# A change to a kernel

A Trainium2 kernel in raw Bass. Each change is traced through the code before it is run; then its result is given, and at the end why.

## The inputs

From the reference program:

~~~python
D_MODEL = 1024
BATCH = 1
SEQ = 256
DEPTH = 2
N_MEM = 256
HEAD_DIM = 64
SWA_HEADS = 8
SWA_KV_HEADS = 2
SWA_GROUP = SWA_HEADS // SWA_KV_HEADS
WINDOW = 128
SB_HEADS = 8
SB_BLOCK = 128
HGRN_HEAD_DIM = 128
HGRN_HEADS = D_MODEL // HGRN_HEAD_DIM
HGRN_CHUNK = 32
XA_HEADS = 4
XA_HEAD_DIM = D_MODEL // XA_HEADS
D_FF = 128 * ((8 * D_MODEL // 3 + 127) // 128)
CONV_WIDTH = 3
ROPE_THETA = 10000.0
EPS = 1e-6
N_EVEN = (DEPTH + 1) // 2
N_ODD = DEPTH // 2
SWA_Q_W = SWA_HEADS * HEAD_DIM
SWA_KV_W = SWA_KV_HEADS * HEAD_DIM
SB_W = SB_HEADS * HEAD_DIM
AB_IN = SWA_Q_W + 2 * SWA_KV_W + 3 * SB_W
AB_OUT = SWA_Q_W + SB_W
N_MIXERS = 2
POOL_WINDOWS = (2, 4, 8, 16)
POOL_GROUPS = len(POOL_WINDOWS)
POOL_GROUP_DIM = D_MODEL // POOL_GROUPS
N_HEADS = 16
N_KV_GROUPS = 4
HEADS_PER_GROUP = N_HEADS // N_KV_GROUPS
HEAD_DIM_2 = D_MODEL // N_HEADS
Q_DIM = N_HEADS * HEAD_DIM_2
KV_DIM = N_KV_GROUPS * HEAD_DIM_2
N_BRANCHES = 3
CMP_STRIDE = 16
CMP_BLOCK = 2 * CMP_STRIDE
def setup_inputs(seed=0):
    out = dict(first_inputs(seed))
    for name, value in second_inputs(seed + 1).items():
        if name != "x":
            out[name + "_2"] = value
    return out
def setup_inputs(seed=0):
    import zlib
    import numpy as np
    out = dict(_drawn_inputs(seed))
    spreads = {}
    factors = {'norm_cross': 8.0,
     'norm_mem': 5.31,
     'swa_q_norm': 5.954,
     'swa_k_norm': 7.579,
     'hgrn_o_norm': 3.441,
     'xa_q_norm': 8.0,
     'xa_k_norm': 7.681,
     'nsa_pe_k_2': 23.017,
     'nsa_pe_v_2': 3.737,
     'swa_sinks': 8.0}
    for name, (base, spread) in spreads.items():
        noise = np.random.default_rng([zlib.crc32(name.encode()), seed]).standard_normal(out[name].shape)
        drawn = base * np.exp(spread * noise) if base else spread * noise
        out[name] = __import__('jax').numpy.asarray(drawn.astype(out[name].dtype))
    for name, factor in factors.items():
        out[name] = (out[name] * factor).astype(out[name].dtype)
    return out
~~~

## The kernel

This version passes the check below. Parts that the changes do not touch are left out, as marked.

~~~python
from contextlib import ExitStack
import concourse.bass as bass
import numpy as np
from concourse import mybir
F32 = mybir.dt.float32
F32R = mybir.dt.float32r
I32 = mybir.dt.int32
U32 = mybir.dt.uint32
ALU = mybir.AluOpType
ACT = mybir.ActivationFunctionType
AX = mybir.AxisListType.X
P = 128
# ... lines 13 to 15 left out
BLK = T
# ... lines 17 to 24 left out
HALF = MOE_FF // 2
ALPHA = 4.0 ** 0.25
NCMP = 15
# ... lines 28 to 36 left out
        self.name, self.kind, self.n, self.g, self.e, self.a = name, kind, n, g, e, a
# ... lines 38 to 41 left out
    for layer in range(2):
# ... lines 43 to 51 left out
    for name, kind, n in order:
# ... lines 53 to 61 left out
PHASES, PER_EXPERT, SLOTS = plan()
ARENA = 53184
FIRST = SLOTS - 8 * PER_EXPERT
AHEAD = 3
STREAM = SLOTS + DEPTH
CONST = {}
# ... lines 68 to 73 left out
N_CONST = _at
# ... lines 75 to 84 left out
def build(nc, stream, x_in, mem_in, pos_in, params, consts, stage_consts, w1_in, out):
    ctx = ExitStack()
    with ctx:
# ... lines 88 to 90 left out
        def sb(name, cols, dt=F32):
            at = used[0]
# ... lines 93 to 96 left out
        def over(name, first, cols, dt=F32, skip=0):
            return nc.alloc_sbuf_tensor_at(name, [P, cols], dt, offset=placed[first] + skip * 4)
        def sem(name):
            return ctx.enter_context(nc.semaphore(name))
# ... lines 101 to 110 left out
        const = sb("const", N_CONST)
        par = sb("par", N_PARAM)
        stage = sb("stage", 1024)
        zero = sb("zero", P, F32R)
        small = sb("small", 640)
        idx = sb("idx", 16, U32)
        few = sb("few", 1, I32)
        work = sb("work", 52 * BLK)
        probs_t = over("probs_t", "ahi", 2048)
# ... lines 120 to 125 stand in the diff
        def C(name, a=0, n=None):
            at, size = CONST[name]
            return const[:, at + a:at + (size if n is None else a + n)]
        def R(name, a=0, n=1):
            return par[:, PARAM[name][0] + a:PARAM[name][0] + a + n]
        def W(block, n=1):
            return work[:, block * BLK:(block + n) * BLK]
        def Wc(col, n):
            return work[:, col:col + n]
        def xb(b, n=1):
            return x[:, b * BLK:(b + n) * BLK]
        def banks(b, n=2):
            return ps[:, b:b + n, :].rearrange("p b c -> p (b c)")
        def r3(ap, b):
            return ap.rearrange("p (b c) -> p b c", b=b)
# ... lines 141 to 155 left out
        stage_loaded = sem("stage_loaded")
# ... lines 157 to 160 left out
        zero_ready = sem("zero_ready")
# ... lines 162 to 179 left out
        dup_ready = sem("dup_ready")
        dup_copied = sem("dup_copied")
# ... lines 182 to 188 stand in the diff
        pt_ready = sem("pt_ready")
        pt_copied = sem("pt_copied")
# ... lines 191 to 266 left out
        FEW_TAKE = 24 * BLK
# ... lines 268 to 272 left out
        SWA_U, XA_U, NSA_U = 0, (4, 6), 8
        SWA_O, SB_O, XA_O, NSA_O = 0, 4, (8, 10), 12
        PROBS = [Wc(10752, 1024), Wc(11776, 1024), hf[:, 0:1024]]
        MEAN_BANK = (4, 0, 3, 0)
        STATS = (0, 32, 576)
# ... lines 278 to 281 left out
        CMP_COLS = (20 * BLK, 24 * BLK)
        PCT = (2048, 8192)
# ... lines 284 to 289 stand in the diff
        SB_T = [Wc(4608 + 1024 * i, 1024) for i in range(2)]
        def place(kind, h):
            return h if kind == "xa" else (h % 2) * 2 + h // 2
        def key_tiles(kind, qt):
            return 1 if kind != "xa" and qt == 0 else 2
        def units(kind):
            if kind == "swa":
                return [(g, qt, 0) for g in range(2) for qt in range(2)]
# ... lines 298 to 303 stand in the diff
            if not (isinstance(value, int) and value <= 0):
                eng.wait_ge(s, value)
# ... lines 306 to 318 left out
        def _(sp):
            sp.dma_start(x[:, :], x_in).then_inc(x_loaded, 16)
            sp.dma_start(const[:, :], consts).then_inc(params_loaded, 16)
            sp.dma_start(par[:, :], params).then_inc(params_loaded, 16)
            sp.dma_start(Wc(10752, 256).bitcast(I32), pos_in).then_inc(positions_loaded, 16)
# ... lines 324 to 343 left out
        def _(pool):
            def split_lo(g, e=0, odd=0):
# ... lines 346 to 355 stand in the diff
                def expert(e, odd):
                    for g in range(FIRST + DEPTH, FIRST + DEPTH + PER_EXPERT):
                        split_lo(g, e, odd)
                expert_pairs(pool, expert)
        @block.scalar
        def _(act):
            chain = [0]
            def link(ins):
                chain[0] += 1
                ins.then_inc(act_step, 1)
                act.wait_ge(act_step, chain[0])
# ... lines 367 to 379 left out
            def norm_act(n, count, eps):
                act.wait_ge(sums_ready, n + 1)
                link(nc.scalar.activation(rstd[:, :], ps[:, 7, 0:BLK], ACT.Ln, scale=1.0 / count, bias=eps_ap(eps)))
                nc.scalar.activation(rstd[:, :], rstd[:, :], ACT.Exp, scale=-0.5).then_inc(rstd_ready, 1)
# ... lines 384 to 387 left out
            def softmax_act(kind, u0):
                load_exp()
                us = units(kind)
                for step in range(len(us) + 2):
                    if step < len(us):
                        u = u0 + step
                        act.wait_ge(negmax_ready, u + 1)
# ... lines 395 to 403 stand in the diff
                        u = u0 + step - 2
                        nk = P * key_tiles(kind, us[step - 2][1])
                        act.wait_ge(pt_ready, u + 1)
                        at_least(act, pv_done, u - 1)
                        nc.scalar.activation(r3(PT[u % 2], 4)[:, :, 0:nk], r3(banks(2), 4)[:, :, 0:nk], ACT.Copy).then_inc(pt_copied, 1)
# ... lines 409 to 426 left out
            def silu_gate(ph, s, e=0):
# ... lines 428 to 430 left out
                nc.scalar.activation(Wc(512 * bank, BLK), ps[:, bank, 0:BLK], ACT.Silu).then_inc(gate_act, 1)
# ... lines 432 to 482 left out
            def log_decays():
# ... lines 484 to 486 left out
                for h in range(8):
                    ins = nc.scalar.activation(HG_D[0][:, h * BLK:(h + 1) * BLK], W(8 + h), ACT.Ln,
                                               scale=small[:, 440 + h:441 + h], bias=small[:, 432 + h:433 + h])
# ... lines 490 to 592 left out
            with act.Else():
                def expert(e, odd):
                    for part in range(2):
                        gu, down = PHASES[f"moe_gu{part}"], PHASES[f"moe_down{part}"]
# ... lines 597 to 605 left out
        def _(pe):
# ... lines 607 to 611 left out
            def keep_warm(bank, n):
                for _ in range(n):
                    mm(ps[:, bank, 0:BLK], zero[:, :], zero[:, :].unsqueeze(1).to_broadcast([P, 2, P]), start=True, stop=True)
# ... lines 615 to 632 left out
            def proj_pe(name, h, then=None, idle=0, norm=None):
                ph = PHASES[name]
                for s in range(ph.n):
                    proj_slot(ph, s, h=h, idle=0 if s else idle, norm=None if s else norm)
                    if then is not None and s in then:
                        then[s]()
            def down_slot(ph, s, a0, e=0, odd=0):
# ... lines 640 to 642 left out
                for c in range(2):
                    m = slice((2 * s + c) * BLK, (2 * s + c + 1) * BLK)
                    pe.wait_ge(act_ready, e * (2 * HALF) + (a0 + 2 * s + c + 1))
                    for b in range(NB):
                        w = slice((c * NB + b) * P, (c * NB + b + 1) * P)
                        last = split_mm(ps[:, 3 + b // 2, (b % 2) * BLK:(b % 2 + 1) * BLK], hi[:, w], lo[:, w], ahi[:, m], alo[:, m],
                                        False, False, skip_group_check=True)
                last.then_inc(slot_used, 1)
            def acc_zero(start, stop):
                for b in range(4):
                    last = mm(ps[:, 3 + b, :], zero[:, :], zero[:, :].unsqueeze(1).to_broadcast([P, 4, P]), start=start, stop=stop,
                              skip_group_check=True)
                return last
            def sums_pe(src, bank, wait):
# ... lines 657 to 663 left out
            def layer_norm_pe(i, wait, idle):
# ... lines 665 to 667 left out
            def ffn_pe(layer, h, norm, idle):
                at_least(pe, acc_drained, QUARTERS * layer)
                for i in range(4):
# ... lines 671 to 676 left out
                    else:
                        if i == 1:
                            acc_zero(True, False)
                        for s in range(ph.n):
                            down_slot(ph, s, a0)
                acc_zero(False, True).then_inc(acc_ready, 1)
            def turn(dst, src):
# ... lines 684 to 712 stand in the diff
                            for kt in range(key_tiles(kind, us[step - 2][1])):
                                n = h * 2 + kt
                                last = turn(ps[:, 2 + n // 4, (n % 4) * P:(n % 4 + 1) * P],
                                            PROBS[u % 3][:, h * 256 + kt * P:h * 256 + (kt + 1) * P])
                        last.then_inc(pt_ready, 1)
                    if step >= 3:
                        u = u0 + step - 3
# ... lines 720 to 731 stand in the diff
                                for eb in range(2):
                                    n = 2 * h + eb
                                    for kt in range(2):
# ... lines 735 to 750 stand in the diff
                proj_pe(f"kv{layer}", h, idle=22, then={1: lambda: norm_pe(layer * 4 + 2)})
                def turn_values():
                    pe.wait_ge(banks_drained, PHASES[f"kv{layer}"].e + PHASES[f"kv{layer}"].n)
# ... lines 754 to 772 left out
                keep_warm(4, 20)
                pe.wait_ge(heads_ready, 2 + layer)
                softmax_pe("xa", XA_U[layer], XA_O[layer],
# ... lines 776 to 782 stand in the diff
            def swa_sums():
                pe.wait_ge(head_sq, 1)
# ... lines 785 to 798 left out
            pe.wait_ge(banks_drained, PHASES["ab_in"].e + PHASES["ab_in"].n)
            for tt in range(2):
                turn(ps[:, 4, tt * P:(tt + 1) * P], W(5)[:, tt * P:(tt + 1) * P])
                for b in range(4):
                    last = turn(ps[:, 5 + tt, b * P:(b + 1) * P], W(14 + b)[:, tt * P:(tt + 1) * P])
# ... lines 804 to 809 stand in the diff
                       lambda g, h, kt, br: Wc(9472 + kt * P + g * 64, 64))
            pe.wait_ge(o_drained, 4)
            for st in range(6):
# ... lines 813 to 833 left out
                if st >= 2:
# ... lines 835 to 838 left out
                    at_least(pe, o_drained, o - 1)
# ... lines 840 to 906 left out
            ph = PHASES["pool"]
            wait_lo(pe, ph.g)
# ... lines 909 to 915 stand in the diff
                        w = slice(((g * 2 + b) * 2 + c) * P, ((g * 2 + b) * 2 + c + 1) * P)
                        m = slice((2 * g + c) * BLK, (2 * g + c + 1) * BLK)
# ... lines 918 to 964 left out
            mm(ps[:, 3, 0:60], C("rot"), small[:, 288:348], start=True, stop=True).then_inc(cmp_rot, 1)
            keep_warm(7, 8)
            pe.wait_ge(cmp_roped, 1)
            for qt in range(2):
                for h in range(16):
                    g, rows = h // 4, slice(64 * (h % 2), 64 * (h % 2) + 64)
                    at = (qt * 8 + h // 2) * NCMP
# ... lines 972 to 988 left out
            for n in range(4):
                for h in range(8):
                    head = (n // 2) * 8 + h
                    last = turn(ps[0:NCMP, 2 * n + h // 4, (h % 4) * P:(h % 4 + 1) * P],
                                Wc(10240 + ((head % 2) * 16 + (n % 2) * 8 + head // 2) * NCMP, NCMP))
# ... lines 994 to 999 stand in the diff
                       lambda g, h, kt, br: Wc(7168 + 512 * br + kt * 256 + g * 64, 64),
                       cmp=lambda g, h, qt: (rstd[0:NCMP, g * 64:(g + 1) * 64],
                                             Wc(PCT[g // 2] + ((g % 2) * 4 + h) * 256 + qt * P, P)[0:NCMP, :]))
            proj_pe("nsa_out", 16)
            layer_norm_pe(2, lambda c: pe.wait_ge(banks_drained, PHASES["nsa_out"].e + c + 1), 20)
            pe.wait_ge(rstd_ready, 11)
            keep_warm(7, 24)
            for b in range(NB):
                if b % 2 == 0:
                    pe.wait_ge(x_ready, QUARTERS * 2 + b // 2 + 1)
                mm(ps[0:8, 0, 0:BLK], R("router", b * 8, 8), xb(b), start=(b == 0), stop=(b == NB - 1)).then_inc(logits_t, 1)
            keep_warm(7, 4)
            pe.wait_ge(logits_kept, 1)
            for tt in range(2):
                last = nc.tensor.transpose(ps[:, 1, tt * 8:(tt + 1) * 8], W(50)[0:8, tt * P:(tt + 1) * P], C("ident")[0:8, 0:8])
            last.then_inc(logits_ps, 1)
            for tt in range(2):
                for c in range(NB):
                    last = turn(ps[:, 3 + 2 * tt + c // 4, (c % 4) * P:(c % 4 + 1) * P], x[:, c * BLK + tt * P:c * BLK + (tt + 1) * P])
            last.then_inc(x_turned, 1)
# ... lines 1020 to 1037 left out
            def few_gu(gu, s, e, j):
# ... lines 1039 to 1042 left out
                for c in range(NB):
                    at = slice(c * P, (c + 1) * P)
# ... lines 1045 to 1069 left out
            def few_expert(e):
                pe.wait_ge(gathered, e + 1)
                for part in range(2):
                    gu, down = PHASES[f"moe_gu{part}"], PHASES[f"moe_down{part}"]
# ... lines 1074 to 1128 left out
        def _(dve):
# ... lines 1130 to 1136 left out
            def link(ins):
                step(ins)
                sync()
            def split_lo(g, e=0, odd=0):
                dve.wait_ge(hi_ready, e * PER_EXPERT + (g + 1))
                V.tensor_tensor(wlo[g % RAWS][:, :], raw[g % RAWS][:, :], whi[hi_at(g, odd)][:, :].bitcast(F32),
                                ALU.subtract).then_inc(lo_ready[g % RAWS], 1)
# ... lines 1144 to 1146 left out
            def proj_copy(name, b0, then=None):
                ph = PHASES[name]
                for s in range(ph.n):
                    drain(ph, s, lambda bank, s: V.tensor_copy(Wc(s * 512 + b0 * BLK, 512), ps[:, bank, :]))
                    if then is not None and s in then:
                        then[s]()
                    split_lo(ph.g + s + AHEAD)
                dve.wait_ge(banks_drained, ph.e + ph.n)
# ... lines 1155 to 1204 left out
            def layer_norm(i, g_at, last=False):
# ... lines 1206 to 1212 left out
                def scale(c):
# ... lines 1214 to 1223 left out
                if last:
                    staged(scale, shift)
# ... lines 1226 to 1232 stand in the diff
                    if st < len(us):
                        u = u0 + st
# ... lines 1235 to 1253 stand in the diff
                        pr, s0, nk = PROBS[u % 3], STATS[u % 3], P * key_tiles(kind, qt)
                        dve.wait_ge(exp_done, u + 1)
                        if kind == "swa":
                            link(V.tensor_tensor(small[:, s0 + 4:s0 + 8], small[:, s0 + 4:s0 + 8], small[:, s0 + 12:s0 + 16], ALU.add))
                        link(V.reciprocal(small[:, s0 + 16:s0 + 20], small[:, s0 + 4:s0 + 8]))
                        if kind == "nsa":
                            at = 64 + qt * 48 + g * 12
                            coef = small[:, s0 + 16:s0 + 20].rearrange("p (par j) -> p par j", par=2)
                            link(V.tensor_tensor(coef, coef, small[:, at:at + 12].rearrange(
                                "p (j par b) -> p par j b", j=2, par=2)[:, :, :, br + 1], ALU.mult))
                        for h in range(4):
                            ins = V.tensor_scalar(pr[:, h * 256:h * 256 + nk], pr[:, h * 256:h * 256 + nk],
                                                  small[:, s0 + 16 + h:s0 + 17 + h], None, ALU.mult)
                        ins.then_inc(probs_ready, 1)
                    if st >= 3:
                        u = u0 + st - 3
                        g, qt, br = us[st - 3]
# ... lines 1271 to 1277 stand in the diff
                src = banks(bank)[:, 0:n * width].rearrange("p (b c) -> p b c", b=n)
                link(V.tensor_copy(view(hh), src))
                V.tensor_tensor(view(hl), src, view(hh).bitcast(F32), ALU.subtract).then_inc(o_drained, 1)
            def conv_ffn(layer, l, alpha):
                conv = l is not None
                for i in range(4):
# ... lines 1284 to 1289 left out
                    for s in range(ph.n):
# ... lines 1291 to 1294 left out
                        if conv:
# ... lines 1296 to 1300 left out
                            for tap in (1, 2):
# ... lines 1302 to 1307 left out
                                    if (tap, b) != (2, 1):
                                        step(ins)
# ... lines 1310 to 1319 stand in the diff
                        split_act(s, f)
                dve.wait_ge(acc_ready, layer + 1)
                for c in range(QUARTERS + 1):
                    if c < QUARTERS:
                        V.scalar_tensor_tensor(out=xs(c), in0=xs(c), scalar=alpha, in1=ps[:, 3 + c, :], op0=ALU.mult,
                                               op1=ALU.add).then_inc(acc_drained, 1)
# ... lines 1326 to 1329 left out
            def split_act(s, f):
                at = slice(s * BLK, (s + 1) * BLK)
                link(V.tensor_copy(ahi[:, at], f))
                V.tensor_tensor(alo[:, at], f, ahi[:, at].bitcast(F32), ALU.subtract).then_inc(act_ready, 1)
            def xa(layer, before):
# ... lines 1335 to 1360 left out
                def keep_values():
                    dve.wait_ge(v_turned, 2 + layer)
                    V.tensor_copy(W(24, 8), banks(4, 4)).then_inc(v_copied, 1)
# ... lines 1364 to 1368 left out
                        scale_heads(range(4), 0, "xa_k", 46, 1)
                proj_copy(f"q{layer}", 16, {s: lambda s=s: after_slot(s) for s in range(4)})
# ... lines 1371 to 1377 stand in the diff
                dve.wait_ge(o_drained, outputs)
                V.memset(small[:, 639:640], 0.0).then_inc(h_ready, QUARTERS)
            def rope(dst, rot_ps, n, cos, sin, tmp):
                wide = lambda t: t.unsqueeze(1).to_broadcast([P, n, t.shape[-1]])
# ... lines 1382 to 1389 stand in the diff
            link(V.tensor_scalar(ang, ang, C("invf"), None, ALU.mult))
            link(V.tensor_scalar(turns, ang, float(1.0 / (2.0 * np.pi)), ROUND, ALU.mult, ALU.add))
# ... lines 1392 to 1404 left out
            def swa_squares():
                dve.wait_ge(banks_drained, 3)
                V.tensor_tensor(W(18, 5), W(0, 5), W(0, 5), ALU.mult).then_inc(head_sq, 1)
            def swa_normed():
                dve.wait_ge(head_rstd, 1)
                step(V.scalar_tensor_tensor(out=W(0, 4), in0=W(0, 4), scalar=R("swa_q"), in1=W(23, 4), op0=ALU.mult, op1=ALU.mult))
                V.scalar_tensor_tensor(out=W(4), in0=W(4), scalar=R("swa_k"), in1=W(27), op0=ALU.mult, op1=ALU.mult).then_inc(rope_in, 1)
            def swa_rope():
# ... lines 1413 to 1415 left out
                dve.wait_ge(sines_ready, 1)
                rope(W(0, 5), banks(3, 3)[:, 0:5 * BLK], 5, W(34), W(33), W(28, 5)).then_inc(heads_ready, 1)
# ... lines 1418 to 1430 stand in the diff
                    dve.wait_ge(z_ready, u + 1)
                    at_least(dve, a_ready, u - 2)
                    V.tensor_tensor(r3(PROBS[u % 3], 2), r3(banks(0), 2), stage[:, 512:1024].unsqueeze(1).to_broadcast([P, 2, 512]),
                                    ALU.add).then_inc(z_masked, 1)
                if 1 <= st < 5:
# ... lines 1436 to 1438 left out
                    V.scalar_tensor_tensor(out=t, in0=z, scalar=0.0, in1=t, op0=ALU.max, op1=ALU.add).then_inc(sp_ready, 1)
                    dve.wait_ge(cs_ready, u + 1)
                    V.tensor_tensor(z, z, banks(2), ALU.subtract).then_inc(d_ready, 1)
# ... lines 1442 to 1453 left out
            V.tensor_tensor(small[:, 408:416], R("lb", 8, 8), small[:, 408:416], ALU.subtract).then_inc(hg_lb, 1)
# ... lines 1455 to 1458 left out
            V.tensor_scalar(small[:, 440:448], small[:, 432:440], -1.0, 1.0, ALU.mult, ALU.add).then_inc(hg_lb_ready, 1)
# ... lines 1460 to 1475 left out
            def decays(k):
# ... lines 1477 to 1484 left out
                else:
                    half = P >> lv
# ... lines 1487 to 1490 left out
            def weigh(k):
                lv, d = HG_ROUNDS[k], HG_D[k % 3]
                half = P >> lv if lv else P
# ... lines 1494 to 1501 left out
            def keep(k):
# ... lines 1503 to 1505 left out
                at = 0 if lv == "diag" else lv
                dve.wait_ge(hg_s, k + 1)
                at_least(dve, hg_a, k)
                mask = stage[:, at * P:(at + 1) * P].bitcast(I32)
# ... lines 1510 to 1570 left out
            for g in range(4):
                if g < 3:
                    dve.wait_ge(pool_ps, g + 1)
                else:
                    dve.wait_ge(slot_used, PHASES["pool"].g + 1)
# ... lines 1576 to 1580 left out
            dve.wait_ge(banks_drained, PHASES["pool"].e + 1)
# ... lines 1582 to 1585 left out
            def cmp_clear():
# ... lines 1587 to 1591 left out
            def cmp_columns():
# ... lines 1593 to 1601 left out
            def nsa_rope(which, turned):
                dve.wait_ge(rope_rot, turned)
                dve.wait_ge(stage_loaded, 64)
                for n in which:
                    ins = rope(W(ROPED[n], 2), ps[:, ROPE_BANK[n], :], 2, stage[:, 512:768], stage[:, 768:1024], rope_tmp[:, 2 * (n % 2) * BLK:2 * (n % 2) * BLK + 2 * BLK])
# ... lines 1607 to 1613 stand in the diff
            dve.wait_ge(cmp_kv, 1)
            step(V.tensor_copy(rstd[0:NCMP, :], ps[0:NCMP, 2, 64:320]))
            V.tensor_copy(small[:, 288:348], ps[:, 2, 0:60]).then_inc(cmp_kv_copied, 1)
            dve.wait_ge(cmp_rot, 1)
            dve.wait_ge(cmp_kv_copied, 1)
            rope(small[:, 288:348], ps[:, 3, 0:60], 4, C("cend_cos"), C("cend_sin"), small[:, 348:408]).then_inc(cmp_roped, 1)
# ... lines 1620 to 1622 left out
            pc = Wc(10240, 480)
            for n in range(4):
                odd, qt = n // 2, n % 2
# ... lines 1626 to 1631 left out
            V.tensor_tensor(rows_of(pc), rows_of(pc), wide(small[:, 512:544]), ALU.subtract).then_inc(cmp_shifted, 1)
# ... lines 1633 to 1636 left out
            for n in range(4):
                odd, qt = n // 2, n % 2
# ... lines 1639 to 1643 left out
            V.tensor_tensor(rows_of(pc), rows_of(pc), wide(small[:, 544:576]), ALU.mult).then_inc(cmp_probs, 1)
            dve.wait_ge(dup_ready, 2)
            V.tensor_copy(W(20, 8), banks(0, 4)).then_inc(dup_copied, 1)
            dve.wait_ge(v_turned, 4)
            V.tensor_copy(W(28, 4), banks(6, 2)).then_inc(v_copied, 1)
            dve.wait_ge(cmp_turned, 1)
            for n in range(4):
                ins = V.tensor_copy(r3(Wc(PCT[n // 2], 2048)[0:NCMP, :], 8)[:, :, (n % 2) * P:(n % 2 + 1) * P],
                                    banks(2 * n)[0:NCMP, :].rearrange("p (h t) -> p h t", h=8))
# ... lines 1653 to 1659 stand in the diff
            layer_norm(2, 16, last=True)
            dve.wait_ge(logits_t, NB)
# ... lines 1662 to 1690 left out
            with dve.If(few_flag(dve)):
                def take_of(n):
                    at, place_at = FEW_TAKE + n * P, 448 + (n % 2) * 8 + n // 2
# ... lines 1694 to 1713 left out
                def few_keep_lo(e, j):
                    at = slice(j % HALF * P, (j % HALF + 1) * P)
                    dve.wait_ge(few_act_hi, e * (2 * HALF) + (j + 1))
                    V.tensor_tensor(alo[:, at], ps[:, 7, 0:P], ahi[:, at].bitcast(F32), ALU.subtract).then_inc(act_ready, 1)
                def add_y(e, r):
                    half = slice(1024 * r, 1024 * (r + 1))
                    dve.wait_ge(spread_out, e * 2 + (r + 1))
                    dve.wait_ge(y_added, e * 2 + (r + 1))
                    V.tensor_tensor(x[:, half], x[:, half], banks(5), ALU.add).then_inc(y_added, 1)
                def few_expert(e):
                    for part in range(2):
                        gu, down = PHASES[f"moe_gu{part}"], PHASES[f"moe_down{part}"]
                        for s in range(gu.n):
                            bank, j = (gu.g + s) % BANKS, part * HALF + s
                            dve.wait_ge(gate_act, e * (2 * HALF) + (gu.a + s + 1))
# ... lines 1729 to 1744 left out
                for c in range(QUARTERS):
                    dve.wait_ge(spread_out, 2 * EXPERTS - 1 + c // 2)
                    V.tensor_tensor(xs(c), xs(c), ps[:, (5, 6, 3, 4)[c], :], ALU.add).then_inc(acc_drained, 1)
            with dve.Else():
                split_h(x)
                dve.wait_ge(x_tokens, 1)
                for tt in range(2):
                    ins = V.tensor_tensor(r3(Wc(tt * 1024, 1024), 8), C("ident").unsqueeze(1).to_broadcast([P, 8, P]),
                                          small[:, 576 + 8 * tt:584 + 8 * tt].unsqueeze(2).to_broadcast([P, 8, P]), ALU.mult)
                    if tt == 0:
                        step(ins)
                ins.then_inc(cw_diag, 1)
                dve.wait_ge(cw_ps, 1)
                cw = W(16, 8)
# ... lines 1759 to 1765 left out
                with dve.Fori(0, EXPERTS) as e:
                    for part in range(2):
                        gu = PHASES[f"moe_gu{part}"]
                        for s in range(gu.n):
# ... lines 1770 to 1772 left out
                            dve.wait_ge(gate_act, e * (2 * HALF) + (gu.a + s + 1))
                            V.tensor_tensor(f, Wc(512 * bank, BLK), ps[:, bank, BLK:2 * BLK], ALU.mult).then_inc(banks_drained, 1)
                            dve.wait_ge(banks_drained, e * (2 * HALF) + (gu.e + s + 1))
# ... lines 1776 to 1778 left out
                for c in range(QUARTERS):
                    V.scalar_tensor_tensor(out=xs(c), in0=xs(c), scalar=ALPHA, in1=ps[:, 3 + c, :], op0=ALU.mult,
                                           op1=ALU.add).then_inc(acc_drained, 1)
# ... lines 1782 to 1808 left out
def _constants():
# ... lines 1810 to 1830 left out
    swa = (k <= q) & (k + P > q)
# ... lines 1832 to 1834 left out
    for lv in range(1, HG_LEVELS + 1):
        half = P >> lv
# ... lines 1837 to 1840 left out
    nsa = np.concatenate([by_query(k <= q), np.cos(ang), np.sin(ang)], 1)
# ... lines 1842 to 1845 left out
    for layer in range(2):
# ... lines 1847 to 1891 left out
~~~

## The check

Each version is built for the chip and then run in the instruction-level simulator with its race detector on. The run must end, and the outputs must be finite and agree with the reference within bounds. A version can fail by a data race, a semaphore race, a deadlock, NaN or inf, wrong values, a read of memory that it has not written, or a refusal by the build. The simulator fills memory that was never written with NaN and refuses most reads of bytes that still belong to an earlier tile.

## Change 1, to the kernel above

~~~diff
--- before.py
+++ after.py
@@ -120,6 +120,8 @@
         hg_values = over("hg_values", "ahi", 2048)
         hg_d0 = over("hg_d0", "ahi", 2048, skip=2048)
         hg_d1 = over("hg_d1", "ahi", 2048, skip=4096)
+        mask_r = over("mask_r", "stage", 512, F32R)
+        ident_r = over("ident_r", "const", P, F32R)
         rope_tmp = over("rope_tmp", "alo", 4 * BLK)
         ps = ctx.enter_context(nc.psum_tensor("ps", [P, 8, 512], F32))
         assert used[0] <= nc.sbuf_base, (used[0], nc.sbuf_base)
@@ -182,7 +184,7 @@
         v_turned = sem("v_turned")
         v_copied = sem("v_copied")
         scores_ready = sem("scores_ready")
-        scores_masked = sem("scores_masked")
+        mask_rounded = sem("mask_rounded")
         negmax_ready = sem("negmax_ready")
         exp_done = sem("exp_done")
         probs_ready = sem("probs_ready")
@@ -284,6 +286,7 @@
         HG_D = [hg_d0[:, :], hg_d1[:, :], hf[:, :]]
         HG_ROUNDS = ["diag", 7, 0, 1, 2, 3, 4, 5, 6]
         HG_OUT = [W((2 * s + 8) if s < 4 else (2 * s - 8 if s < 8 else 2 * s), 2) for s in range(16)]
+        SCORE_BANK = (0, 6)
         halves = lambda t, half: t.rearrange("p (n t) -> p n t", t=2 * half)
         hg_tiles = lambda t: t.rearrange("p (h n t) -> p h n t", h=8, n=2)
         HG_A = W(40, 12).rearrange("p (h n t) -> p h n t", h=8, n=3)
@@ -298,6 +301,10 @@
             if kind == "nsa":
                 return [(g, qt, br) for g in range(4) for qt in range(2) for br in range(2)]
             return [(0, qt, 0) for qt in range(2)]
+        def score_scale(kind):
+            return 256 ** -0.5 if kind == "xa" else 64 ** -0.5
+        def o_bank(kind, o):
+            return 4 * (1 - o % 2) if kind == "xa" else 4 + o % 2
         def hi_at(g, odd=0):
             return (g + odd * PER_EXPERT) % DEPTH
         def at_least(eng, s, value):
@@ -346,10 +353,6 @@
                 pool.wait_ge(hi_ready, e * PER_EXPERT + (g + 1))
                 nc.gpsimd.tensor_tensor(wlo[g % RAWS][:, :], raw[g % RAWS][:, :], whi[hi_at(g, odd)][:, :].bitcast(F32),
                                         ALU.subtract).then_inc(lo_ready[g % RAWS], 1)
-            for ph in PHASES.values():
-                if ph.kind == "gu" and ph.g < FIRST:
-                    for s in range(ph.n):
-                        split_lo(ph.g + s + AHEAD)
             with pool.If(few_flag(pool)):
                 pass
             with pool.Else():
@@ -395,9 +398,10 @@
                         probs, s0, nk = PROBS[u % 3], STATS[u % 3], P * key_tiles(kind, us[step][1])
                         if kind == "swa":
                             nc.scalar.activation(small[:, s0 + 12:s0 + 16], small[:, s0 + 8:s0 + 12], ACT.Exp)
+                        scores = banks(SCORE_BANK[u % 2])
                         for h in range(4):
-                            ins = nc.scalar.activation(probs[:, h * 256:h * 256 + nk], probs[:, h * 256:h * 256 + nk],
-                                                       ACT.Exp, bias=small[:, s0 + h:s0 + h + 1],
+                            ins = nc.scalar.activation(probs[:, h * 256:h * 256 + nk], scores[:, h * 256:h * 256 + nk],
+                                                       ACT.Exp, scale=score_scale(kind), bias=small[:, s0 + h:s0 + h + 1],
                                                        accum_out=small[:, s0 + 4 + h:s0 + 5 + h])
                         ins.then_inc(exp_done, 1)
                     if step >= 2:
@@ -684,29 +688,34 @@
                 return nc.tensor.transpose(dst, src, C("ident"))
             def softmax_pe(kind, u0, o0, q_at, k_at, v_at, cmp=None):
                 us = units(kind)
-                def warm(step, n):
-                    if kind != "xa":
-                        keep_warm(7, n)
-                    elif step < 3:
-                        keep_warm(4, 2 * n)
                 branches = 2 if kind == "nsa" else 1
                 for step in range(len(us) + 3):
                     if step < len(us):
                         u = u0 + step
                         g, qt, br = us[step]
                         nk = P * key_tiles(kind, qt)
-                        if step:
-                            warm(step, 4)
-                        at_least(pe, scores_masked, u)
+                        bank = SCORE_BANK[u % 2]
+                        if step >= 2:
+                            pe.wait_ge(exp_done, u - 1)
+                        if kind == "xa":
+                            keep_warm(4, 8 if step else 0)
+                        else:
+                            m0 = P if kind == "nsa" and qt == 1 else 0
+                            for _ in range(2):
+                                for j in range(2):
+                                    mm(r3(ps[:, bank + j, :], 2)[:, :, m0:nk], ident_r[:, :],
+                                       mask_r[:, qt * 256 + m0:qt * 256 + nk].unsqueeze(1).to_broadcast([P, 2, nk - m0]),
+                                       start=True, stop=False, skip_group_check=True)
                         for h in range(4):
+                            at = place(kind, h)
                             for last_c, (q, kk) in zip((False, True) if kind == "xa" else (True,), zip(q_at(g, h, qt), k_at(g, h, br))):
-                                at = place(kind, h)
-                                last = mm(ps[:, at // 2, (at % 2) * 256:(at % 2) * 256 + nk], q, kk[:, 0:nk],
-                                          start=(not last_c or kind != "xa"), stop=last_c)
+                                last = mm(ps[:, bank + at // 2, (at % 2) * 256:(at % 2) * 256 + nk], q, kk[:, 0:nk],
+                                          start=kind == "xa" and not last_c, stop=last_c, skip_group_check=True)
                         last.then_inc(scores_ready, 1)
                     if 2 <= step <= len(us) + 1:
                         u = u0 + step - 2
-                        warm(step, 4)
+                        if kind == "xa" and step == 2:
+                            keep_warm(4, 8)
                         pe.wait_ge(probs_ready, u + 1)
                         at_least(pe, pt_copied, u)
                         for h in range(4):
@@ -720,12 +729,16 @@
                         g, qt, br = us[step - 3]
                         o = o0 + (step - 3) // branches
                         kts = key_tiles(kind, qt)
-                        warm(step, 4)
                         pe.wait_ge(pt_copied, u + 1)
                         if br == 0:
                             at_least(pe, o_drained, o - 1)
-                        bank = 4 + 2 * (o % 2)
+                        bank = o_bank(kind, o)
                         pt = PT[u % 2]
+                        out_at = lambda h: ps[64 * (h % 2):64 * (h % 2) + 64, bank, (h // 2) * P:(h // 2 + 1) * P]
+                        if cmp is not None and br == 0:
+                            for h in range(4):
+                                vc, pc = cmp(g, h, qt)
+                                mm(out_at(h), vc, pc, start=h < 2, stop=False, skip_group_check=True)
                         for h in range(4):
                             at = 2 * place(kind, h)
                             if kind == "xa":
@@ -735,16 +748,9 @@
                                         last = mm(ps[:, bank + n // 4, (n % 4) * P:(n % 4 + 1) * P], v_at(g, h, kt, eb),
                                                   pt[:, (at + kt) * P:(at + kt + 1) * P], start=(kt == 0), stop=(kt == 1))
                                 continue
-                            half = 64 * (h % 2)
-                            dst = ps[half:half + 64, bank, (h // 2) * P:(h // 2 + 1) * P]
-                            fresh = h < 2
-                            if cmp is not None and br == 0:
-                                vc, pc = cmp(g, h, qt)
-                                mm(dst, vc, pc, start=fresh, stop=False, skip_group_check=True)
-                                fresh = False
                             for kt in range(kts):
-                                last = mm(dst, v_at(g, h, kt, br), pt[:, (at + kt) * P:(at + kt + 1) * P],
-                                          start=(fresh and kt == 0 and br == 0), stop=(kt == kts - 1 and br == branches - 1),
+                                last = mm(out_at(h), v_at(g, h, kt, br), pt[:, (at + kt) * P:(at + kt + 1) * P],
+                                          start=(h < 2 and kt == 0 and br == 0 and cmp is None), stop=(kt == kts - 1 and br == branches - 1),
                                           skip_group_check=True)
                         last.then_inc(pv_done, 1)
             def xa_pe(layer, h):
@@ -776,7 +782,8 @@
                            lambda g, h, qt: [W(16 + 2 * h + c)[:, qt * P:(qt + 1) * P] for c in range(2)],
                            lambda g, h, br: [W(2 * h + c) for c in range(2)],
                            lambda g, h, kt, eb: Wc(6144 + kt * 1024 + (2 * h + eb) * P, P))
-                proj_pe(f"o{layer}", h + 2, idle=16)
+                keep_warm(6, 16)
+                proj_pe(f"o{layer}", h + 2)
             pe.wait_ge(params_loaded, 32)
             pe.wait_ge(zero_ready, 1)
             norm_pe(0)
@@ -804,6 +811,7 @@
             last.then_inc(v_turned, 1)
             pe.wait_ge(dup_copied, 1)
             pe.wait_ge(v_copied, 1)
+            pe.wait_ge(mask_rounded, 1)
             softmax_pe("swa", SWA_U, SWA_O,
                        lambda g, h, qt: [W(2 * g + h // 2)[64 * (h % 2):64 * (h % 2) + 64, qt * P:(qt + 1) * P]],
                        lambda g, h, br: [W(35 + g)[64 * (h % 2):64 * (h % 2) + 64, :]],
@@ -909,7 +917,7 @@
             hi, lo = whi[hi_at(ph.g)], wlo[ph.g % RAWS]
             pe.wait_ge(banks_drained, ph.e)
             for g in range(4):
-                keep_warm(7, 16 if g else 24)
+                keep_warm(7, 0 if g else 20)
                 pe.wait_ge(h_ready, QUARTERS * 12 + g + 1)
                 for b in range(2):
                     for c in range(2):
@@ -994,6 +1002,7 @@
             last.then_inc(cmp_turned, 1)
             pe.wait_ge(dup_copied, 2)
             pe.wait_ge(cmp_ready, 1)
+            pe.wait_ge(mask_rounded, 2)
             softmax_pe("nsa", NSA_U, NSA_O,
                        lambda g, h, qt: [W(2 * g + h // 2)[64 * (h % 2):64 * (h % 2) + 64, qt * P:(qt + 1) * P]],
                        lambda g, h, br: [W(20 + 4 * br + g)[64 * (h % 2):64 * (h % 2) + 64, :]],
@@ -1226,7 +1235,7 @@
                     dve.wait_ge(x_ready, QUARTERS * (i + 1))
                 else:
                     staged(scale, shift, hi_of, to_lo(x))
-            def softmax_dve(kind, u0, o0, scale, mask, o_blocks):
+            def softmax_dve(kind, u0, o0, o_blocks):
                 us = units(kind)
                 branches = 2 if kind == "nsa" else 1
                 for st in range(len(us) + 3):
@@ -1235,19 +1244,13 @@
                         g, qt, br = us[st]
                         pr, s0, nk = PROBS[u % 3], STATS[u % 3], P * key_tiles(kind, qt)
                         dve.wait_ge(scores_ready, u + 1)
-                        at_least(dve, pt_ready, u - 2)
-                        if mask is None:
-                            V.tensor_scalar(pr, banks(0), scale, None, ALU.mult).then_inc(scores_masked, 1)
-                        else:
-                            V.scalar_tensor_tensor(out=r3(pr, 4)[:, :, 0:nk], in0=r3(banks(0), 4)[:, :, 0:nk], scalar=scale,
-                                                   in1=mask(qt)[:, 0:nk].unsqueeze(1).to_broadcast([P, 4, nk]),
-                                                   op0=ALU.mult, op1=ALU.add).then_inc(scores_masked, 1)
-                        dve.wait_ge(scores_masked, u + 1)
-                        link(V.tensor_reduce(small[:, s0:s0 + 4], r3(pr, 4)[:, :, 0:nk], AX, ALU.max))
+                        link(V.tensor_reduce(small[:, s0:s0 + 4], r3(banks(SCORE_BANK[u % 2]), 4)[:, :, 0:nk], AX, ALU.max))
                         if kind == "swa":
-                            link(V.tensor_tensor(small[:, s0:s0 + 4], small[:, s0:s0 + 4], R("sinks", 4 * g, 4), ALU.max))
+                            link(V.scalar_tensor_tensor(out=small[:, s0:s0 + 4], in0=small[:, s0:s0 + 4], scalar=score_scale(kind),
+                                                        in1=R("sinks", 4 * g, 4), op0=ALU.mult, op1=ALU.max))
                             link(V.tensor_tensor(small[:, s0 + 8:s0 + 12], R("sinks", 4 * g, 4), small[:, s0:s0 + 4], ALU.subtract))
-                        V.tensor_scalar(small[:, s0:s0 + 4], small[:, s0:s0 + 4], -1.0, None, ALU.mult).then_inc(negmax_ready, 1)
+                        V.tensor_scalar(small[:, s0:s0 + 4], small[:, s0:s0 + 4], -1.0 if kind == "swa" else -score_scale(kind), None,
+                                        ALU.mult).then_inc(negmax_ready, 1)
                     if 1 <= st <= len(us):
                         u = u0 + st - 1
                         g, qt, br = us[st - 1]
@@ -1271,7 +1274,7 @@
                         if br == branches - 1:
                             o = o0 + (st - 3) // branches
                             dve.wait_ge(pv_done, u + 1)
-                            evacuate(o, o_blocks(g), qt * P, 4 + 2 * (o % 2))
+                            evacuate(o, o_blocks(g), qt * P, o_bank(kind, o))
             def evacuate(o, blocks, col, bank, width=P):
                 b0, n = blocks
                 view = lambda t: t[:, :].rearrange("p (b c) -> p b c", b=NB)[:, b0:b0 + n, col:col + width]
@@ -1310,10 +1313,12 @@
                                 if tap == 1:
                                     sync()
                             ins.then_inc(banks_drained, 1)
+                            split_lo(ph.g + s + AHEAD)
                             dve.wait_ge(banks_drained, ph.e + s + 1)
                             dve.wait_ge(gate_act, ph.a + s + 1)
                             link(V.tensor_tensor(f, buf[:, 0:BLK], buf[:, BLK:2 * BLK], ALU.mult))
                         else:
+                            split_lo(ph.g + s + AHEAD)
                             dve.wait_ge(gate_act, ph.a + s + 1)
                             V.tensor_tensor(f, buf[:, 0:BLK], ps[:, bank, BLK:2 * BLK], ALU.mult).then_inc(banks_drained, 1)
                             dve.wait_ge(banks_drained, ph.e + s + 1)
@@ -1371,7 +1376,7 @@
                 scale_heads((0, 1), 16, "xa_q", 42, 2)
                 scale_heads((2, 3), 16, "xa_q", 42, 3).then_inc(heads_ready, 1)
                 dve.wait_ge(heads_ready, 2 + layer)
-                softmax_dve("xa", XA_U[layer], XA_O[layer], 256 ** -0.5, None, lambda g: (0, 8))
+                softmax_dve("xa", XA_U[layer], XA_O[layer], lambda g: (0, 8))
                 attention_whole(XA_O[layer] + 2)
                 proj_add(f"o{layer}", square=True)
             def attention_whole(outputs):
@@ -1382,8 +1387,12 @@
                 link(V.tensor_tensor(r3(tmp, n), r3(rot_ps, n), wide(sin), ALU.mult))
                 link(V.tensor_tensor(r3(dst, n), r3(dst, n), wide(cos), ALU.mult))
                 return V.tensor_tensor(dst, dst, tmp, ALU.add)
-            V.memset(zero[:, :].bitcast(F32), 0.0).then_inc(zero_ready, 1)
+            V.memset(zero[:, :].bitcast(F32), 0.0)
             dve.wait_ge(params_loaded, 32)
+            V.tensor_copy(ident_r[:, :], C("ident")).then_inc(zero_ready, 1)
+            def round_mask(loads):
+                dve.wait_ge(stage_loaded, 16 * loads)
+                V.tensor_copy(mask_r[:, :], stage[:, 0:512]).then_inc(mask_rounded, 1)
             dve.wait_ge(positions_loaded, 16)
             ang, turns, pos = W(43), W(44), W(42)
             link(V.tensor_copy(ang, pos.bitcast(I32)))
@@ -1418,13 +1427,13 @@
             def swa_keys_copied():
                 dve.wait_ge(dup_ready, 1)
                 V.tensor_copy(W(35, 2), ps[:, 3, :]).then_inc(dup_copied, 1)
-            proj_copy("ab_in", 0, {2: swa_squares, 4: swa_normed, 6: swa_rope, 8: swa_keys_copied})
+            proj_copy("ab_in", 0, {1: lambda: round_mask(1), 2: swa_squares, 4: swa_normed, 6: swa_rope, 8: swa_keys_copied})
             step(V.tensor_scalar(W(6, 4), W(6, 4), 64 ** -0.5, None, ALU.mult))
             dve.wait_ge(v_turned, 1)
             step(V.tensor_copy(W(37), ps[:, 4, 0:256]))
             V.tensor_copy(W(38, 4), banks(5)).then_inc(v_copied, 1)
             dve.wait_ge(stage_loaded, 16)
-            softmax_dve("swa", SWA_U, SWA_O, 64 ** -0.5, lambda qt: stage[:, qt * 256:(qt + 1) * 256], lambda g: (2 * g, 2))
+            softmax_dve("swa", SWA_U, SWA_O, lambda g: (2 * g, 2))
             for st in range(6):
                 if st < 4:
                     u = st
@@ -1607,7 +1616,7 @@
                     if n < 5:
                         step(ins)
                 return ins
-            proj_copy("nsa_in", 0, {1: cmp_clear, 7: cmp_columns, 8: lambda: nsa_rope(range(4), 2)})
+            proj_copy("nsa_in", 0, {0: lambda: round_mask(4), 1: cmp_clear, 7: cmp_columns, 8: lambda: nsa_rope(range(4), 2)})
             dve.wait_ge(cmp_hidden, 1)
             V.tensor_copy(small[:, 280:282], ps[:, 7, 188:317:128]).then_inc(cmp_bias, 1)
             nsa_rope((4, 5), 3).then_inc(heads_ready, 1)
@@ -1653,7 +1662,7 @@
                 if n < 3:
                     step(ins)
             ins.then_inc(cmp_ready, 1)
-            softmax_dve("nsa", NSA_U, NSA_O, 64 ** -0.5, lambda qt: stage[:, qt * 256:(qt + 1) * 256], lambda g: (2 * g, 2))
+            softmax_dve("nsa", NSA_U, NSA_O, lambda g: (2 * g, 2))
             attention_whole(NSA_O + 8)
             proj_add("nsa_out", ALPHA)
             split_lo(FIRST + AHEAD)
~~~

### Trace

**1.** Hunks in order.
- `mask_r` (512 F32R columns over `stage`) and `ident_r` (P columns over `const`) are added.
- Semaphore `scores_masked` goes and `mask_rounded` comes.
- `SCORE_BANK = (0, 6)`, `score_scale` and `o_bank` are added.
- Pool loses its `split_lo` loop over "gu" phases below FIRST.
- ACT's exp reads PSUM `banks(SCORE_BANK[u % 2])`, with a scale, and writes PROBS.
- PE scores: mask matmuls go first, then scores with start off outside xa, under a wait on `exp_done`. Most warm matmuls go.
- PE outputs move to `o_bank`, and cmp products for all four heads come first.
- xa gets `keep_warm(6, 16)` in place of `idle=16`.
- Two PE waits on `mask_rounded` are added, and the pool warm counts change.
- DVE softmax drops the PSUM-to-PROBS pass, reduces from PSUM, and evacuates from `o_bank`.
- `conv_ffn` gets `split_lo` in both arms.
- `zero_ready` moves to the ident copy, and `round_mask` is hooked into `ab_in` slot 1 and `nsa_in` slot 0.

**2.** Overlays. Is `ident_r` written before it is read? DVE runs `wait_ge(params_loaded, 32)`, which covers both DMAs, then `V.tensor_copy(ident_r[:, :], C("ident")).then_inc(zero_ready, 1)`. PE waits for `zero_ready` 1 before any matmul. The memset of `zero` now has no increment, but it stands ahead of the copy on the strict FIFO DVE queue, and the bytes are disjoint. The copy harms no other constant only if "ident" starts at column 0 of `const`; the CONST table is left out. If it does, the copy is in place and rounds 0 and 1 exactly. The body of `sb` that fills `placed` is also left out.

**3.** `mask_r`. First use: `round_mask(1)` waits for `stage_loaded` 16, copies columns 0:512 in place and raises `mask_rounded` to 1; PE waits for 1 before the swa softmax. Second use: `round_mask(4)` waits for 64, the value `nsa_rope` already needs in slot 8, and PE waits for `mask_rounded` 2. Can the earlier wait hang? In `proj_copy` the hook runs before that slot's `split_lo`, so DVE has split through `nsa_in.g + 2`. ACT's placement of the fourth stage load is left out, so this stays a small risk. Can a stage reload hit PE's mask reads? Those reads precede `scores_ready`, and DVE still reads stage columns 512:1024 in the block after swa. A reload ordered after that block is also ordered after the mask reads. ACT's own wait is left out.

**4.** Mask matmul shapes. swa qt=0: nk=128, m0=0, output [P,2,128], moving `mask_r[:, 0:128]` broadcast to 2. swa qt=1: nk=256, columns 256:512, 512 outputs, one bank. nsa qt=1: m0=128, columns 384:512, output columns 128:256 of each half. Both operands are F32R in SBUF, both written as F32R by DVE, and the output is fp32 PSUM. That is legal in the same form as `keep_warm`.

**5.** Does `for _ in range(2)` add the mask twice? Both passes have `start=True`. The Trainium skill's PSUM page says `first_mm` clears the bits over the whole bank for the written quadrants and overwrites, so the second pass replaces the first. Each mm writes both halves of its bank, so no later start clears a finished half. Scores then run with start off and accumulate where the mask set bits. In nsa qt=1, columns 0:128 have clear bits, so the scores overwrite. Those keys are all at or below the query, so their mask is 0. This closes well.

**6.** Row tiles. Even heads read partitions 0:64 and have `place` 0 and 1, hence `bank`. Odd heads read 64:128 and have `place` 2 and 3, hence `bank+1`. Different row tiles stay in different banks. For xa, the start flag is `not last_c`, the same as before.

**7.** Scaling. Was s·scale + mask, is (s + mask)·scale. An eighth of a large negative mask still gives exp 0; the literal in `by_query` is left out, and an infinity there would give 0·inf in the matmul. ACT computes exp(scale·x + bias). The bias is −scale·max for xa and nsa. In swa, max(scale·max, sink) is formed first and then multiplied by −1.0. The sink difference at s0+8 uses the scaled maximum. The values agree.

**8.** Score bank reuse. u=0 takes banks 0-1, u=1 takes 6-7, and u=2 takes 0-1 after `pe.wait_ge(exp_done, u - 1)` = 1, so exp of unit 0 is done. DVE's reduce of unit 0 came before `negmax_ready`, hence before that exp. Middle, nsa u=15: waits for 14, unit 13 done. Last, u=23: waits for 22, unit 21 done. Steps 0 and 1 have no such wait. swa follows `v_copied`, which covers banks 5-6. nsa follows `cmp_ready`, raised after all banks 0-7 were copied. xa follows `heads_ready`, after DVE's value copies.

**9.** PROBS overwrite. The removed `at_least(dve, pt_ready, u - 2)` guarded three-slot reuse. ACT is now the first writer. At its step for unit u-1 it copied unit u-3 after `act.wait_ge(pt_ready, (u-3)+1)`, which is u-2. For u=3 it has waited for 1; for u=23, for 21. The same guarantee now comes from ACT. In a phase's first units, `negmax_ready` follows DVE and PE work that ends the older uses.

**10.** Output banks. swa and nsa put o in banks 4 and 5 alternately, 256 columns on two partition halves, so one bank suffices. `o_drained >= o - 1` frees the bank of o-2. xa fills two banks: o=8 in 4-5 and o=9 in 0-1. Do banks 0-1 still hold u=4 scores? PE has already waited for `probs_ready` 6, after exp of units 4 and 5. u=6, 7 with o=10, 11 repeat this. xa's `keep_warm(4, ...)` runs only at steps 1 and 2, before o=8 starts at step 3.

**11.** xa tail. `keep_warm(6, 16)` touches bank 6, whose reader was unit 5 or 7, finished by the same `probs_ready`. DVE may still be evacuating banks 0-1. Could the projection write bank 0? It runs with h+2, and `attention_whole` raises `h_ready` only after `o_drained` reaches its count. Dropping `idle=16` removes the early warm matmuls that might have used another bank. The body of `proj_slot` is left out, but its inputs are the evacuated blocks.

**12.** cmp order. h=0 starts on partitions 0:64, h=1 on 64:128, and h=2, 3 use columns 128:256 with clear bits. All later products have start off, since `cmp is None` is false. In swa, h<2 starts at kt 0 and h=2, 3 overwrite clear bits. No later start wipes a partial sum.

**13.** Softmax cycle. PE step 2 needs exp of the phase's first unit, which needs only scores and DVE's first reduce. Transposes of s-2 need `probs_ready` from DVE iteration s-1. pv of s-3 needs ACT's copy at step s-1. DVE iteration s needs scores s, which PE issues at the top of step s. No cycle appears.

**14.** Moved splits. Pool's indices `ph.g + s + AHEAD` match those DVE now uses once per gu slot, so the `lo_ready` totals stay. The wait on `hi_ready` is the same. In the conv arm `banks_drained` is incremented before the split; in the other arm the split comes first. The split there needs `hi_ready` three slots ahead, which follows from `slot_used` if DEPTH is at least 3. The DEPTH in force and ACT's order in these loops are left out. PE's current slot depends on banks released in earlier DVE slots, so no printed line closes a loop. wlo reuse has the guard that Pool's version had.

**15.** PSUM collisions. At one time DVE reduces one score pair, ACT reads the other pair or banks 2-3, PE writes a score pair that is free, banks 2-3 or the current output bank, and DVE evacuates the other output bank. `pt_copied` guards banks 2-3. Dropping `keep_warm(7)` inside the swa and nsa softmax is needed for bank 7 and is done.

**16.** Weighing. No printed line fails. The riskiest access is ACT's direct write to PROBS without DVE's old guard; `act.wait_ge(pt_ready, u + 1)` one step earlier closes it. What remains is unseen: the place of "ident" in `const`, ACT's timing of the stage loads, and ACT's order in the FFN. The forecast is a pass.

Verdict before the run: it passes the check (chance of passing: 81 in 100).

### Result

The version read memory that it had not written, or went out of bounds.

~~~text
RuntimeError: Attempt to read data for sbuf tensor const_72 (id: 30) accessed memory that's potentially conflicting with
  - ident_r_85 (line 98, 
~~~

## Trying a fix

The message, cut after "line 98,", says a read through `const` met bytes that now belong to `ident_r`, the tile placed over `const` by `over`. The change's `V.tensor_copy(ident_r[:, :], C("ident"))` writes P columns there and so takes them over. Afterwards `turn`, the router transpose and the `cw_diag` product still read `C("ident")`, hence `const`. Equal values do not help. Step 2 checked values and order only. That "ident" starts at column 0 is likely but not printed; elsewhere other constants would be hit. The repair tried here sends every later identity read through `ident_r` and places it exactly over "ident". Changing `C` covers all callers and needs no extra space. `mask_r` needs no such mend: printed reads of `stage` columns 0:512 follow a reload.

~~~diff
--- before.py
+++ after.py
@@ -122,5 +122,5 @@
         hg_d1 = over("hg_d1", "ahi", 2048, skip=4096)
         mask_r = over("mask_r", "stage", 512, F32R)
-        ident_r = over("ident_r", "const", P, F32R)
+        ident_r = over("ident_r", "const", P, F32R, skip=CONST["ident"][0])
         rope_tmp = over("rope_tmp", "alo", 4 * BLK)
         ps = ctx.enter_context(nc.psum_tensor("ps", [P, 8, 512], F32))
@@ -128,4 +128,6 @@
         def C(name, a=0, n=None):
             at, size = CONST[name]
+            if name == "ident":
+                return ident_r[:, a:(size if n is None else a + n)].bitcast(F32)
             return const[:, at + a:at + (size if n is None else a + n)]
         def R(name, a=0, n=1):
@@ -1390,5 +1392,5 @@
             V.memset(zero[:, :].bitcast(F32), 0.0)
             dve.wait_ge(params_loaded, 32)
-            V.tensor_copy(ident_r[:, :], C("ident")).then_inc(zero_ready, 1)
+            V.tensor_copy(ident_r[:, :], const[:, CONST["ident"][0]:CONST["ident"][0] + P]).then_inc(zero_ready, 1)
             def round_mask(loads):
                 dve.wait_ge(stage_loaded, 16 * loads)
~~~

Only the rounding copy now reads the identity through `const`, before `ident_r` takes the bytes; later calls of `C("ident")` read their owner, as F32, and 0 and 1 survive rounding. PE waits for `zero_ready` first. Remaining risks are a conflict check wider than the bytes read, which would also strike other constants or `stage` beside `mask_r`, and a fault hidden until now, such as the wait for `stage_loaded` 64 in `nsa_in` slot 0. A pass is more likely than not. Chance of passing: 70 in 100.

The patched version passed the check.

The run bears out that the refused read went through `const` to bytes that `ident_r` had taken; it was not run on a chip. Which constant that read meant stays open, because the place of "ident" is not printed and the patch both adds `skip` to `ident_r` and changes the name used by the identity reads. If "ident" starts at column 0, the patched program moves the same bytes in the same order, so only the check is quieted. If it starts elsewhere, change 1 wrote the identity over other bytes of `const`, and `skip` mends that. `skip` was not tested alone. "values and order only" is false: step 2 also weighed "no other constant". That `stage` reads "follow a reload" guesses at ACT's left-out loads.

## Why change 1 failed

The rule that decides the case comes from the check's statement and the message: the simulator refuses most reads of bytes last written through one tensor under the name of another laid over them. Before the change no printed line wrote those bytes under a second name, so `const` kept them and `C("ident")` was a legal read.

On a chip the failing reads would likely be harmless if "ident" heads `const`: the copy is then in place, 0 and 1 should survive rounding, and PE waits for `zero_ready` before its first matmul. Not run on a chip.

The trace in hindsight. Step 2 went wrong. It asked whether `ident_r` is written before it is read and judged order, layout and values, but never who reads those bytes under the name `const` afterwards. The printed `return nc.tensor.transpose(dst, src, C("ident"))`, a context line of the diff, answers that. Step 16 named the place of "ident" in `const` as a risk, yet as a question of layout, not of ownership. Its "No printed line fails" is false: if "ident" heads `const`, `turn` holds one of the reads that the simulator would refuse, and if not, the printed `ident_r = over("ident_r", "const", P, F32R)` puts the tile in the wrong place.

Step 3 has the same gap for `mask_r` over `stage`: it checked times and columns, not names. There the printed later reads of columns 0:512 as `stage`, such as the mask in `keep`, need a fresh stage load in between; the patched version keeps that overlay unchanged and passes.

Step 14 left DEPTH open, although the printed inputs and the kernel may use that name differently; nothing in the result turns on it.

To carry over. When a change lays a second tensor over a live one and writes through it, list every later read of those bytes and check that each uses the new name or follows a fresh write under the old one, even where the copy is in place and the values do not change.
